# A change to a kernel

A Trainium2 kernel in raw Bass. Each change is traced through the code before it is run; then its result is given, and at the end why.

## The inputs

From the reference program:

~~~python
D_MODEL = 1024
BATCH = 1
SEQ = 1024
DEPTH = 2
CHUNK = 64
Q_BLOCK = 128
N_MIXERS = 2
BRANCH_WIDTH = D_MODEL
IN_WIDTH = 4 * BRANCH_WIDTH
SB_HEADS = 16
SB_HEAD_DIM = BRANCH_WIDTH // SB_HEADS
DIFF_HEADS = 8
DIFF_HEAD_DIM = BRANCH_WIDTH // (2 * DIFF_HEADS)
N_DIFF_LAYERS = DEPTH // N_MIXERS
ALIBI_MAX_EXP = 8.0
RMS_EPS = 1e-6
NEG_INF = -1e30
kernel_name = "hybrid_stickbreak_diffattn_adaln_trunk"
_drawn_inputs = setup_inputs
def setup_inputs(seed: int = 0) -> dict:
    key = jax.random.key(seed)
    ks = jax.random.split(key, 12)
    d = D_MODEL
    f = jnp.float32
    x = jax.random.normal(ks[0], (BATCH, SEQ, d), f)
    c = jax.random.normal(ks[1], (BATCH, d), f)
    w_ada = jax.random.normal(ks[2], (DEPTH, d, 3 * d), f) * (0.5 * d ** -0.5)
    b_ada = jax.random.normal(ks[3], (DEPTH, 3 * d), f) * 0.01
    g_pre = 1.0 + 0.1 * jax.random.normal(ks[4], (DEPTH, d), f)
    g_post = 1.0 + 0.1 * jax.random.normal(ks[5], (DEPTH, d), f)
    w_in = jax.random.normal(ks[6], (DEPTH, d, IN_WIDTH), f) * d ** -0.5
    w_out = jax.random.normal(ks[7], (DEPTH, BRANCH_WIDTH, d), f) * BRANCH_WIDTH ** -0.5
    diff_lambda = 0.1 * jax.random.normal(ks[8], (N_DIFF_LAYERS, 4, DIFF_HEAD_DIM), f)
    diff_subln = 1.0 + 0.1 * jax.random.normal(ks[9], (N_DIFF_LAYERS, 2 * DIFF_HEAD_DIM), f)
    return {"x": x, "c": c, "w_ada": w_ada, "b_ada": b_ada, "g_pre": g_pre, "g_post": g_post,
            "w_in": w_in, "w_out": w_out, "diff_lambda": diff_lambda, "diff_subln": diff_subln}
def setup_inputs(seed=0):
    import zlib
    import numpy as np
    out = dict(_drawn_inputs(seed))
    spreads = {}
    factors = {'b_ada': 3.234}
    for name, (base, spread) in spreads.items():
        noise = np.random.default_rng([zlib.crc32(name.encode()), seed]).standard_normal(out[name].shape)
        drawn = base * np.exp(spread * noise) if base else spread * noise
        out[name] = __import__('jax').numpy.asarray(drawn.astype(out[name].dtype))
    for name, factor in factors.items():
        out[name] = (out[name] * factor).astype(out[name].dtype)
    return out
~~~

## The kernel

This version passes the check below. Parts that the changes do not touch are left out, as marked.

~~~python
import math
import concourse.bass as bass
from concourse import mybir
F32 = mybir.dt.float32
F32R = mybir.dt.float32r
BF16 = mybir.dt.bfloat16
I32 = mybir.dt.int32
ALU = mybir.AluOpType
ACT = mybir.ActivationFunctionType
AX = mybir.AxisListType
P = 128
D = 1024
S = 1024
KT = D // P
NT = S // P
HALF = 512
PAIRS = D // P
HD = 64
GW = 2 * P
NG = NT // 2
# ... lines 21 to 26 left out
AHEAD = NT // 2
MULS = 3
GROUP = MULS * KT
KB = 1024
def done(n):
    return CREDIT + 1 + n
# ... lines 33 to 35 left out
def shares(total, weights):
    whole, acc, cut = sum(weights), 0, [0]
    for w in weights:
        acc += w
        cut.append(round(total * acc / whole))
    return list(zip(cut[:-1], cut[1:]))
def schedule(z, qk, v, lags):
    steps = range(len(z))
    def end(parts, group):
# ... lines 45 to 51 left out
def trunk(nc, x, c, w_ada, b_ada, g_pre, g_post, w_in, w_out, diff_lambda, diff_subln, out):
# ... lines 53 to 89 left out
    at = [204.125]
# ... lines 91 to 109 left out
    m["pm"] = [nc.alloc_psum_tensor(f"bank{i}", [P, HALF], F32) for i in range(8)]
    assert base + at[0] * KB <= nc.sbuf_usable_end, (base + at[0] * KB, nc.sbuf_usable_end)
    proj = [Projection(nc, m, w_in[layer], "sd"[layer]) for layer in range(DEPTH)]
    proj[0].unloaded = 16
    pro = Prologue(nc, m, sb, proj[0], dict(x=x, c=c, w_ada=w_ada, b_ada=b_ada, g_pre=g_pre, g_post=g_post,
                                            diff_lambda=diff_lambda, diff_subln=diff_subln))
    outp = [OutProjection(nc, m, sb, 0, (6, 7, 4, 5, 2, 3, 0, 1))]
# ... lines 117 to 126 left out
class Prologue:
    PIECE = 4 * P
    OPS = KT + 1
    LOW = KT // 2
    LINKS = 3 * 2
    T = ((0, 1), (6, 7), (0, 1), (6, 7), (6, 7), (4, 1), (6, 7), (4, 1))
    WARM = (24, 12)
    ACC = ((3, 4), (0, 1), (6, 7))
    ROWS = ((0, KT), (KT, 3 * KT * DEPTH), (7 * KT, KT * DEPTH), (9 * KT, KT * DEPTH), (11 * KT, 1))
    N_ROWS = 11 * KT + 1
    def __init__(self, nc, m, sb, proj, inputs):
        self.nc, self.m, self.proj, self.inputs = nc, m, proj, inputs
# ... lines 139 to 156 left out
        def sem(name):
            return nc.alloc_semaphore("p_" + name)
# ... lines 159 to 170 left out
        self.hi_done, self.full_done = sem("h_hi_done"), sem("h_full_done")
        self.lo_done = sem("h_lo_done")
# ... lines 173 to 177 left out
    def sync(self, sp):
# ... lines 179 to 181 left out
        def ada(i, h):
            at = (0, D, self.PIECE, D + self.PIECE)[i]
            ks = slice(h * self.LOW, (h + 1) * self.LOW)
# ... lines 185 to 224 left out
    def scalar(self, act):
        nc, m, st = self.nc, self.m, self.m["stat"]
        inputs = self.inputs
        rows = (inputs["c"].rearrange("b (k p) -> (b k) p", p=P), inputs["b_ada"].rearrange("l (k p) -> (l k) p", p=P),
                inputs["g_pre"].rearrange("l (k p) -> (l k) p", p=P), inputs["g_post"].rearrange("l (k p) -> (l k) p", p=P),
                inputs["diff_subln"])
        for (at, n), source in zip(self.ROWS, rows):
# ... lines 232 to 300 left out
    def vector(self, dve):
# ... lines 302 to 335 left out
        def columns(batch):
            ks = slice(batch * self.LOW, (batch + 1) * self.LOW)
# ... lines 338 to 363 left out
        rows = [self.vec_t[:, at:at + n] for at, n in self.ROWS]
# ... lines 365 to 485 left out
        self.nc, self.m, self.layer = nc, m, layer
        self.hi_done = nc.alloc_semaphore(f"{tag}_h_hi_done")
# ... lines 488 to 520 left out
class Projection:
    def __init__(self, nc, m, w_in, tag):
# ... lines 523 to 525 left out
        self.hi_done = nc.alloc_semaphore(f"{tag}_w_hi_done")
        self.lo_done = nc.alloc_semaphore(f"{tag}_w_lo_done")
        self.group_done = nc.alloc_semaphore(f"{tag}_group_done")
# ... lines 529 to 562 left out
    def multiply(self, pe, pair, first, last, modulation=None, freed=None):
        m, nc = self.m, self.nc
        for n in range(first, last):
            group, i = divmod(n, GROUP)
            kind, half = divmod(group, 2)
            k, part = divmod(i, MULS)
            if (modulation and kind == 0) or (freed and kind == 3):
                k, j = divmod(n - 2 * kind * GROUP, 2 * MULS)
                half, part = divmod(j, MULS)
                i = k * MULS + part
            s = kind % 2
            if i == 0:
                if half == 0:
                    pe.wait_ge(self.hi_done, done(4 * pair + kind))
                    pe.wait_ge(self.lo_done, done(4 * pair + kind))
                if kind == 0:
                    pe.wait_ge(self.sz_done, done(2 * (pair - 1) + half))
                else:
                    pe.wait_ge(self.u_done, done(6 * pair + 2 * (kind - 1) + half))
            if modulation and kind == 0 and part == 0:
                modulation.ready(pe, k)
            w = (m["w_hi"], m["w_hi"], m["w_lo"])[part][s]
            h = (m["h_hi"], m["h_lo"], m["h_hi"])[part]
            mm = nc.tensor.matmul(self.bank[half][:, :], w[:, k, :], h[:, k, half * HALF:(half + 1) * HALF],
                                  start=(i == 0), stop=(i == GROUP - 1))
            if i == GROUP - 1:
                mm.then_inc(self.group_done, 1)
            elif freed and kind == 3 and half == 1 and part == MULS - 1 and k % 2:
                mm.then_inc(freed, 1)
    def keep(self, engine, pair, kind, half, pack, bank=None):
# ... lines 593 to 604 left out
class Packing:
    def __init__(self, nc, m, tag):
        self.nc, self.m = nc, m
        self.hi_done = nc.alloc_semaphore(f"{tag}_pack_hi_done")
        self.lo_done = nc.alloc_semaphore(f"{tag}_pack_lo_done")
        self.key_lo_done = nc.alloc_semaphore(f"{tag}_key_lo_done")
    def rows(self, h):
        return slice(HD * h, HD * h + HD), slice(HD - HD * h, 2 * HD - HD * h)
    def hi(self, act, n):
# ... lines 614 to 616 left out
        self.nc.scalar.activation(dst[other if n >= 4 else own, :], src[own, :], ACT.Copy).then_inc(self.hi_done, 1)
    def key_lo(self, dve, pair, h):
        own, _ = self.rows(h)
        dve.wait_ge(self.hi_done, done(6 * pair + 2 + h))
        self.nc.vector.tensor_tensor(self.m["k_lo"][h][own, :], self.m["uk"][own, :],
                                     self.m["k_hi"][h][own, :].bitcast(F32),
                                     ALU.subtract).then_inc(self.key_lo_done, 1)
    def lo(self, dve, pair, n):
# ... lines 625 to 627 left out
        if n < 2:
            dve.wait_ge(self.hi_done, done(6 * pair + n))
            v.tensor_tensor(m["q"][h][other, :], m["uq"][own, :], m["q"][h][own, :].bitcast(F32),
                            ALU.subtract).then_inc(self.lo_done, 1)
# ... lines 632 to 638 left out
class HeadPacking(Packing):
    def hi(self, act, n):
        h, part = divmod(n, 3)
# ... lines 642 to 644 left out
        self.nc.scalar.activation(dst[other if part == 2 else own, :], src[own, :], ACT.Copy).then_inc(self.hi_done, 1)
    def lo(self, dve, pair, n):
        h, part = divmod(n, 2)
        own, other = self.rows(h)
        m, v = self.m, self.nc.vector
        dve.wait_ge(self.hi_done, done(6 * pair + 3 * h + part))
        if part == 0:
            v.tensor_tensor(m["q"][h][other, :], m["uq"][own, :], m["q"][h][own, :].bitcast(F32),
                            ALU.subtract).then_inc(self.lo_done, 1)
        else:
            v.tensor_tensor(m["k_lo"][h][own, :], m["uk"][own, :], m["k_hi"][h][own, :].bitcast(F32),
                            ALU.subtract).then_inc(self.key_lo_done, 1)
# ... lines 657 to 661 left out
class OutProjection:
    def __init__(self, nc, m, sb, layer, order, before=None):
        self.nc, self.m, self.layer, self.order = nc, m, layer, order
        self.parked = [sb(f"o{layer}_parked{t}", [P, D], F32, 96 + 4 * t) for t in range(AHEAD)]
        self.y_hi = [sb(f"o{layer}_ahead_hi{s}", [P, KT, P], F32R, 112 + 8 * s) for s in range(2)]
        self.y_lo = [sb(f"o{layer}_ahead_lo{s}", [P, KT, P], F32R, 116 - 8 * s) for s in range(2)]
        self.bank = m["pm"][6:8]
        if before:
            self.gate_stored, self.weights_in = before.gate_stored, before.weights_in
# ... lines 671 to 676 stand in the diff
        self.gate_stored = sem("gate_stored")
        self.weights_in = [sem(f"w_loaded{k}") for k in range(KT // 2)]
# ... lines 679 to 684 stand in the diff
        for k in range(0, KT, 2):
            if freed:
                sp.wait_ge(*freed(k // 2))
            sp.dma_start(self.m["wo_raw"][:, k:k + 2, :], w_out[k * P:(k + 2) * P, :]
                         .rearrange("(k p) f -> p k f", p=P)).then_inc(self.weights_in[k // 2], 16)
    def weights_hi(self, act, k):
        act.wait_ge(self.weights_in[k // 2], 16 * self.layer + 16)
        self.nc.scalar.activation(self.m["wo_hi"][:, k, :], self.m["wo_raw"][:, k, :],
                                  ACT.Copy).then_inc(self.weights_hi_done, 1)
    def weights_lo(self, engine, k):
        engine.wait_ge(self.weights_hi_done, KT * self.layer + k + 1)
        engine.tensor_tensor(self.m["wo_lo"][:, k, :], self.m["wo_raw"][:, k, :],
                             self.m["wo_hi"][:, k, :].bitcast(F32), ALU.subtract).then_inc(self.weights_lo_done, 1)
    def products(self, t, h):
# ... lines 699 to 740 stand in the diff
        self.tiles = [(h, 2 * gg + j) for h, gg in groups for j in range(2)]
        self.ch = [len(widths(i)) for _, i in self.tiles]
        self.at = [sum(self.ch[:t]) for t in range(len(self.tiles))]
        self.chunks = sum(self.ch)
    def first(self, h):
        return [head for head, _ in self.tiles].index(h)
# ... lines 747 to 753 stand in the diff
    NB = NCH + 2
    LAG = 3
    VALUES = LAG + 1
    STEPS = TILES + LAG + 1
    GROUPS = 2 * NG
    L, T, O = m["pm"][0:3], m["pm"][3:5], m["pm"][5]
    assert NCH % 3 == 0 and NB % 2 == 0 and LAST.chunks == NCH
# ... lines 761 to 785 left out
    WORK = shares(8 * GROUP, [max(0.0, STEP - c) for c in COST])
    END = [next(s for s in range(TILES) if WORK[s][1] >= (g + 1) * GROUP) for g in range(8)]
    Z_AT = [[half for half in range(2) if END[half] == s] for s in range(TILES)] + [[]] * (STEPS - TILES)
    U_AT = [[divmod(g, 2) for g in range(6) if END[2 + g] == s] for s in range(TILES)]
# ... lines 790 to 794 left out
    LAST_Z = shares(2 * GROUP, [1] * 4 + [0] * (STEPS - 4))
    LAST_Z_AT = [[0, 1] if s == 3 else [] for s in range(STEPS)]
    LAST_ADA_AT = {s: k for k, s in enumerate(range(4, 12))}
    LAST_ADA_GROUP = 4
# ... lines 799 to 806 stand in the diff
    turned, hi_done, lo_done = sem("turned"), sem("hi_done"), sem("lo_done")
    o_done, part_done, y_done = sem("o_done"), sem("part_done"), sem("y_done")
    zsig, summed = sem("zsig"), sem("summed")
    ada_in, ada_summed, ada_done, ada_kept = sem("ada_loaded"), sem("ada_summed"), sem("ada_done"), sem("ada_kept")
    chain, gate_turned, gate_kept = sem("chain"), sem("gate_turned"), sem("gate_kept")
    z_freed = sem("z_freed")
    gate_rows_sb = m["vectors"]
    pack = HeadPacking(nc, m, "s")
    def batch(p, t):
        return of(p).at[t] + (2 if t > 0 else 0)
    def value_batch(p, b):
        return NB * p + of(p).ch[0] + b
# ... lines 819 to 831 left out
    with nc.Block() as block:
        @block.sync
        def _(sp):
# ... lines 835 to 838 left out
            def ada(p, *ks):
                layer, at = (1, (p - 1) * HALF) if not isinstance(p, int) else (0, 2 * D + (0 if p else HALF))
# ... lines 841 to 864 left out
        def _(pe):
# ... lines 866 to 894 left out
            def values(p, g):
                h, gg = of(p).groups[g]
                pe.wait_ge(lo_done, done(last_batch(p, 2 * g + 1)))
                pe.wait_ge(y_done, done(GROUPS * p + g - 1))
# ... lines 899 to 921 left out
            def share(p, s, project, part):
                def cut(f, l):
                    c = f + (l - f) // (4 if s == VALUES else 2)
                    return ((f, c), (c, l))[part]
                if not project:
                    f, l = cut(*LAST_Z[s])
                    proj.multiply(pe, p, 6 * GROUP + f, 6 * GROUP + l, freed=z_freed)
                    outp.multiply(pe, *cut(*MULTIPLY[s]), proj)
                    return
                f, l = cut(*WORK[s])
                z = 2 * GROUP
                proj.multiply(pe, p, 6 * GROUP + min(f, z), 6 * GROUP + min(l, z))
                proj.multiply(pe, p + 1, max(f, z) - z, max(l, z) - z)
            def turn_gates():
                pe.wait_ge(chain, 4)
                pe.wait_ge(y_done, done(GROUPS * PAIRS - 3))
                nc.tensor.transpose(O[0:DEPTH * KT, 3 * P:4 * P], m["gate_col"][:, :],
                                    m["ident"][:, :]).then_inc(gate_turned, 1)
            def pair(p, first, project):
                for s in range(TILES if project else STEPS):
# ... lines 942 to 964 left out
        def _(act):
# ... lines 966 to 979 left out
            def weights_hi(p, t):
                i = of(p).tiles[t][1]
                for n, (k0, w) in enumerate(widths(i)):
                    b = batch(p, t) + n
                    act.wait_ge(turned, done(NB * p + b))
                    if n == 0:
                        act.wait_ge(o_done, done(GROUPS * p + t // 2 - 1))
                    c0 = (t % 2) * P
                    dst = m["wt_hi"][:, k0 // P:(k0 + w) // P, c0:c0 + P]
                    nc.scalar.activation(dst, T[b % 2][:, 0:w].rearrange("p (j q) -> p j q", q=P),
                                         ACT.Copy).then_inc(hi_done, 1)
            def other_part(p, g):
                h = of(p).groups[g][0]
                own, other = slice(HD * h, HD * h + HD), slice(HD - HD * h, 2 * HD - HD * h)
                act.wait_ge(o_done, done(GROUPS * p + g))
                act.wait_ge(summed, done(GROUPS * p + g - 1))
                nc.scalar.activation(m["o_part"][own, :], O[other, 0:GW], ACT.Copy).then_inc(part_done, 1)
            def z_gate(p, half):
                y = m["y"][:, :, :].rearrange("r k t -> r (k t)")
                act.wait_ge(proj.group_done, done(8 * p + 6 + half))
                nc.scalar.activation(y[:, bass.ds(p * S + half * HALF, HALF)], proj.bank[half][:, :],
                                     ACT.Sigmoid).then_inc(zsig, 1)
            def values_hi(p):
                for b in range(2):
                    act.wait_ge(turned, done(value_batch(p, b)))
                    act.wait_ge(o_done, done(GROUPS * p - 1))
                    t3 = value_bank(p, b)[:, :].rearrange("p (j d) -> p j d", d=P)
                    nc.scalar.activation(m["v"][0][:, 4 * b:4 * b + 4, 0:HD], t3[:, :, 0:HD], ACT.Copy)
                    nc.scalar.activation(m["v"][1][:, 4 * b:4 * b + 4, HD:P], t3[:, :, HD:P],
                                         ACT.Copy).then_inc(hi_done, 1)
            def pack_hi(p, n):
# ... lines 1011 to 1016 left out
                pack.hi(act, n)
            def keep_u(p, kind, half, bank=None):
                if kind == 2:
                    act.wait_ge(turned, done(NB * (p - 1) + LOOP.ch[0] + half))
                proj.keep(act, p, kind, half, pack, bank)
            def pair(p, first, project):
                for s in range(TILES if project else STEPS):
                    for t in () if project else AHEAD_AT[s]:
                        act.wait_ge(y_done, done(GROUPS * p + LAST.groups.index((1, outp.order[t] // 2))))
# ... lines 1026 to 1031 stand in the diff
                        other_part(q, g)
                    for q, t in tiles(p, s, first):
                        weights_hi(q, t)
                    for half in (Z_AT if project else LAST_Z_AT)[s]:
# ... lines 1036 to 1038 left out
                    for n in () if first else HI_OWN.get(s, ()):
# ... lines 1040 to 1062 left out
        def _(dve):
# ... lines 1064 to 1067 left out
            def scan(p, t):
                i = of(p).tiles[t][1]
                at = S - P * (i + 1)
                dve.wait_ge(gates, done(NCH * p + of(p).at[t] + of(p).ch[t] - 1))
                keep = m["keep"][KEEP[t]][:, at:S][:, ::-1]
                nc.vector.tensor_tensor_scan(keep, keep, keep, 1.0, ALU.mult, ALU.bypass).then_inc(scanned, 1)
            def weights_lo(p, t):
                i = of(p).tiles[t][1]
                for n, (k0, w) in enumerate(widths(i)):
# ... lines 1077 to 1080 left out
                    nc.vector.tensor_tensor(m["wt_lo"][:, js, c0:c0 + P],
                                            T[b % 2][:, 0:w].rearrange("p (j q) -> p j q", q=P),
                                            m["wt_hi"][:, js, c0:c0 + P].bitcast(F32),
                                            ALU.subtract).then_inc(lo_done, 1)
# ... lines 1085 to 1113 left out
            def finish_ada():
# ... lines 1115 to 1122 left out
                dve.wait_ge(ada_kept, done(PAIRS - 1))
# ... lines 1124 to 1134 left out
            def values_lo(p):
                for b in range(2):
# ... lines 1137 to 1141 left out
                    nc.vector.tensor_tensor(m["v"][1][:, js, 0:HD], t3[:, :, HD:P],
                                            m["v"][1][:, js, HD:P].bitcast(F32), ALU.subtract).then_inc(lo_done, 1)
            def pair(p, first, project):
                for s in range(TILES if project else STEPS):
# ... lines 1146 to 1155 left out
                    for half in (Z_AT if project else LAST_Z_AT)[s]:
                        z_gate(p, half)
                    if not first and s in LO_OWN:
                        pack.lo(dve, p, LO_OWN[s])
                    if project and s in LO_NEXT:
                        pack.lo(dve, p + 1, LO_NEXT[s])
                    if project and s in W_LO_AT:
                        proj.split_lo(nc.vector, p + 1, W_LO_AT[s])
                    ada_at = ADA_AT if project else LAST_ADA_AT
                    if s in ada_at:
                        sum_ada(p, ada_at[s])
# ... lines 1167 to 1172 stand in the diff
                        keep_gates()
            for n in range(4):
                pack.lo(dve, 0, n)
            pair(0, True, True)
            with dve.Fori(1, PAIRS - 1) as p:
                pair(p, False, True)
            pair(PAIRS - 1, False, False)
# ... lines 1180 to 1204 left out
def differential(nc, m, pro, proj, outp, w_out):
# ... lines 1206 to 1209 left out
    NCH = MAPS * sum(BCH)
    NB = sum(BCH) + 2
    LAG = 2
    STEPS = NT + LAG + 1
    L, T, O = m["pm"][0:3], m["pm"][3:5], m["pm"][5]
    RA = 3
    assert NCH % 3 == 0 and NB % 2 == 0
    def ring(t):
        return t % RA
    EARLY = 2
    Z = shares(2 * GROUP, [1] * EARLY + [0] * (STEPS - EARLY))
# ... lines 1221 to 1228 stand in the diff
    logits, biased, negmax, expd = sem("logits"), sem("biased"), sem("negmax"), sem("expd")
    inverse, inverse_lam, weighted = sem("inverse"), sem("inverse_lam"), sem("weighted")
    turned, hi_done, lo_done = sem("turned"), sem("hi_done"), sem("lo_done")
# ... lines 1232 to 1238 stand in the diff
    dist = m["dist"]
    st = m["stat"]
    def col(t, name, n=0):
        at = {"max": 0, "neg": 4, "sum": 6, "inv": 8, "lam": 10}[name]
# ... lines 1243 to 1248 left out
    with nc.Block() as block:
        @block.sync
        def _(sp):
            for kind in range(2, 4):
                proj.load(sp, 0, kind)
# ... lines 1254 to 1261 stand in the diff
                pe.sem_inc(q, CREDIT)
            def score(p, t, n):
                if t == 0 and n == 0:
                    pack.ready(pe, p)
                qs = m["q"][n][:, t * P:(t + 1) * P]
                for c, (k0, w) in enumerate(widths(t)):
                    ch = CAT[t] + n * BCH[t] + c
                    bank = L[ch % 3]
# ... lines 1270 to 1283 left out
            def values(p, g):
                pe.wait_ge(lo_done, done(NB * p + 2 + BAT[2 * g + 1] + BCH[2 * g + 1] - 1))
                pe.wait_ge(log_done, done(NG * p + g - 1))
# ... lines 1287 to 1293 left out
            def sum_squares(p, g):
                pe.wait_ge(o_squared, done(NG * p + g))
                pe.wait_ge(o_kept, done(NG * p + g))
# ... lines 1297 to 1303 left out
                        at = (4 * b + j) * P
                        mm = nc.tensor.transpose(T[b][:, j * P:(j + 1) * P], m["uv"][:, at:at + P], m["ident"][:, :])
                    mm.then_inc(turned, 1)
            def project_share(p, s, project, half):
# ... lines 1308 to 1314 stand in the diff
                        turn_values(p)
                    if s < NT:
                        score(p, s, 0)
                    project_share(p, s, project, 0)
                    if not project:
                        outp.multiply(pe, MULTIPLY[s][0], sum(MULTIPLY[s]) // 2, proj)
                    if s < NT:
                        score(p, s, 1)
                    if s >= 4 and s % 2 == 0:
                        values(p, s // 2 - 2)
                    if LAG <= s < NT + LAG:
                        turn(p, s - LAG)
                    project_share(p, s, project, 1)
                    if not project:
                        outp.multiply(pe, sum(MULTIPLY[s]) // 2, MULTIPLY[s][1], proj)
                    if s >= 4 and s % 2 == 0:
                        sum_squares(p, s // 2 - 2)
            proj.multiply(pe, 0, 0, 6 * GROUP, modulation)
            with pe.Fori(0, PAIRS - 1) as p:
                pair(p, True)
            pair(PAIRS - 1, False)
        @block.scalar
        def _(act):
            for q in (pack.hi_done, expd, hi_done, o_kept, o_squared, log_done, rs_done, zsig, b_scaled,
# ... lines 1339 to 1348 left out
            def scale_second(p, t):
# ... lines 1350 to 1352 left out
                nc.scalar.activation(b, b, ACT.Copy, scale=st[:, lam:lam + 1]).then_inc(b_scaled, 1)
# ... lines 1354 to 1357 left out
            def weights_hi(p, t):
                for n, (k0, w) in enumerate(widths(t)):
                    b = 2 + BAT[t] + n
                    act.wait_ge(turned, done(NB * p + b))
                    if n == 0:
                        act.wait_ge(o_done, done(NG * p + t // 2 - 1))
                    c0 = (t % 2) * P
                    dst = m["wt_hi"][:, k0 // P:(k0 + w) // P, c0:c0 + P]
                    nc.scalar.activation(dst, T[b % 2][:, 0:w].rearrange("p (j q) -> p j q", q=P),
                                         ACT.Copy).then_inc(hi_done, 1)
            def keep_output(p, g):
                act.wait_ge(o_done, done(NG * p + g))
                act.wait_ge(sum_done, done(NG * p + g - 2))
                if g == 0:
                    act.wait_ge(z_gated, done(p))
                else:
                    act.wait_ge(y_done, done(NG * p + g - 2))
                nc.scalar.activation(m["sub_sq"][g % 2][:, :], O[:, 0:GW], ACT.Square).then_inc(o_squared, 1)
                nc.scalar.activation(m["sub_o"][g % 2][:, :], O[:, 0:GW], ACT.Copy).then_inc(o_kept, 1)
            def inverse_root(p, g):
                act.wait_ge(sum_done, done(NG * p + g))
                nc.scalar.activation(m["sub_rs"][0][:, :], O[:, GW:2 * GW], ACT.Ln, scale=1.0 / P,
                                     bias=m["eps"][:, 0:1]).then_inc(log_done, 1)
                act.wait_ge(log_done, done(NG * p + g))
                act.wait_ge(normed, done(NG * p + g - 1))
                nc.scalar.activation(m["sub_rs"][1][:, :], m["sub_rs"][0][:, :], ACT.Exp,
                                     scale=-0.5).then_inc(rs_done, 1)
            def z_gate(p):
                y = m["y"][:, :, :].rearrange("r k t -> r (k t)")[:, bass.ds(p * S, S)]
                act.wait_ge(proj.sz_done, done(2 * p + 1))
                act.wait_ge(y_done, done(NG * p - 1))
                nc.scalar.activation(m["z_sig"][:, :], y, ACT.Sigmoid).then_inc(zsig, 1)
                act.preload_act_table_set("natural_log_exp_and_others")
            def values_hi(p):
                for b in range(2):
                    act.wait_ge(turned, done(NB * p + b))
                    act.wait_ge(o_done, done(NG * p - 1))
                    t3 = T[b][:, :].rearrange("p (j d) -> p j d", d=P)
                    nc.scalar.activation(m["v"][0][:, 4 * b:4 * b + 4, :], t3, ACT.Copy).then_inc(hi_done, 1)
# ... lines 1397 to 1402 left out
            def pair(p, project):
                for s in range(STEPS):
                    for t in () if project else AHEAD_AT[s]:
                        act.wait_ge(y_done, done(NG * p + t // 2))
# ... lines 1407 to 1422 left out
                    if s == EARLY:
                        z_gate(p)
                    if s >= NT and project:
                        for n in ((0, 1, 2, 3), (4, 5), ())[s - NT]:
                            pack_hi(p + 1, n)
                    for kind, half in U_AT[s] if project else ():
# ... lines 1429 to 1436 stand in the diff
            act.wait_ge(pro.lam_sum, 2)
            nc.scalar.activation(m["lam"][:, 6:8], m["lam"][:, 4:6], ACT.Exp).then_inc(pro.lam_exp, 1)
            for kind in range(2):
                for half in range(2):
# ... lines 1441 to 1452 left out
        def _(dve):
# ... lines 1454 to 1458 left out
            dve.wait_ge(dist_done, 1)
            nc.vector.tensor_scalar(m["bias"][:, :], dist[:, :], -slope8, None, ALU.mult).then_inc(table, 1)
            nc.vector.tensor_scalar(m["b"][1][:, :], dist[:, :], slope8, None, ALU.mult).then_inc(table, 1)
            dve.wait_ge(table, 2)
            nc.vector.tensor_tensor(m["bias"][:, :], m["bias"][:, :], m["b"][1][:, :], ALU.min).then_inc(table, 1)
            dve.wait_ge(table, 3)
            nc.vector.memset(m["bias"][0:CHUNK, S - CHUNK:S], NEG).then_inc(table, 1)
            dve.wait_ge(table, 4)
# ... lines 1467 to 1469 left out
            nc.vector.tensor_tensor(lam[:, 0:1], lam[:, 7:8], lam[:, 6:7], ALU.subtract).then_inc(table, 1)
            dve.wait_ge(table, 5)
            nc.vector.tensor_scalar(lam[:, 2:3], lam[:, 0:1], -lam_init, None, ALU.add).then_inc(table, 1)
            nc.vector.tensor_scalar(lam[:, 3:4], lam[:, 1:2], 1.0 - lam_init, None, ALU.mult).then_inc(table, 1)
            dve.wait_ge(table, 7)
# ... lines 1475 to 1513 left out
            def weights_lo(p, t):
                for n, (k0, w) in enumerate(widths(t)):
# ... lines 1516 to 1519 left out
                    nc.vector.tensor_tensor(m["wt_lo"][:, js, c0:c0 + P],
                                            T[b % 2][:, 0:w].rearrange("p (j q) -> p j q", q=P),
                                            m["wt_hi"][:, js, c0:c0 + P].bitcast(F32),
                                            ALU.subtract).then_inc(lo_done, 1)
            def keep_z(p, half):
                y = m["y"][:, :, :].rearrange("r k t -> r (k t)")[:, bass.ds(p * S + half * HALF, HALF)]
                dve.wait_ge(proj.group_done, done(8 * p + 6 + half))
# ... lines 1527 to 1532 left out
            def values_lo(p):
                for b in range(2):
                    dve.wait_ge(hi_done, done(NB * p + b))
                    t3 = T[b][:, :].rearrange("p (j d) -> p j d", d=P)
                    js = slice(4 * b, 4 * b + 4)
                    nc.vector.tensor_tensor(m["v"][1][:, js, :], t3, m["v"][0][:, js, :].bitcast(F32),
                                            ALU.subtract).then_inc(lo_done, 1)
            def pair(p, project):
                for s in range(STEPS):
                    for t in () if project else AHEAD_AT[s]:
                        outp.split_lo(dve, t)
                    if 1 <= s <= NT:
                        invert(p, s - 1)
                    if s < NT:
# ... lines 1547 to 1553 stand in the diff
                    if s == EARLY + 1:
                        z_gate(p)
                    if LAG <= s < NT + LAG:
                        weights_lo(p, s - LAG)
                    if project:
# ... lines 1559 to 1567 stand in the diff
                pair(p, True)
            pair(PAIRS - 1, False)
        @block.gpsimd
        def _(pool):
            for q in (normed, y_done):
                pool.sem_inc(q, CREDIT)
            nc.gpsimd.iota(dist[:, :], pattern=[[-1, S]], base=S - P, channel_multiplier=1).then_inc(dist_done, 1)
            def norm_output(p, g):
                o = m["sub_o"][g % 2][:, :]
                pool.wait_ge(rs_done, done(NG * p + g))
                pool.wait_ge(o_kept, done(NG * p + g))
                nc.gpsimd.tensor_tensor(o, o, m["sub_rs"][1][:, :], ALU.mult).then_inc(normed, 1)
                pool.wait_ge(normed, done(NG * p + g))
# ... lines 1581 to 1583 left out
                nc.gpsimd.tensor_tensor(y, o, y, ALU.mult).then_inc(y_done, 1)
            def pair(p, project):
                for s in range(STEPS):
                    for kind in SPLIT_AT[s] if project else ():
# ... lines 1588 to 1594 stand in the diff
            modulation.gpsimd(pool)
            for kind in range(2, 4):
                proj.split_lo(pool, 0, kind)
            with pool.Fori(0, PAIRS - 1) as p:
                pair(p, True)
            pair(PAIRS - 1, False)
def project_out(nc, m, sb, sems, layer, outp, source, target, gate_rows, next_proj):
    FRESH = NT - AHEAD
    y_hi = [outp.y_hi[0], sb(f"o{layer}_y_hi", [P, KT, P], F32R, 120)]
    y_lo = [outp.y_lo[0], sb(f"o{layer}_y_lo", [P, KT, P], F32R, 124)]
    xt = [sb(f"o{layer}_x{s}", [P, D], F32, 128 + 4 * s) for s in range(2)]
# ... lines 1606 to 1610 left out
    T = [m["pm"][4:6], m["pm"][6:8]]
    gate_in, loaded, stored = sems["gate_loaded"], sems["x_loaded"], sems["stored"]
    hi_done, lo_done, product = outp.hi_done, outp.lo_done, outp.product
# ... lines 1614 to 1625 left out
    def tokens(n):
        return outp.order[n // 2 + (AHEAD if n % 2 else 0)] * P
# ... lines 1628 to 1631 left out
    def rows(n):
        return slice(tokens(n), tokens(n) + P)
# ... lines 1634 to 1636 left out
    with nc.Block() as block:
        @block.sync
        def _(sp):
            for n in range(2):
                sp.dma_start(xt[n][:, :], source[rows(n), :]).then_inc(loaded[n], 16)
            if layer == 0:
                sp.wait_ge(outp.gate_stored, 16)
            sp.dma_start(gate[:, :], gate_rows[layer:layer + 1, :].broadcast_to([P, D])).then_inc(gate_in, 16)
            for n in range(NT):
                sp.wait_ge(added, BEFORE + n + 1)
                sp.dma_start(target[rows(n), :], res[n % 2][:, :]).then_inc(stored[n % 2], 16)
# ... lines 1648 to 1774 left out
        def _(pe):
            def multiply(j):
                pe.wait_ge(lo_done, outp.splits(AHEAD + j))
                for h in range(2):
                    if j >= 2:
                        pe.wait_ge(scaled, 2 * (BEFORE + 2 * (j - 2) + 1) + h + 1)
                    for k in range(KT):
                        for i, (y, w) in enumerate(((y_hi, "wo_hi"), (y_hi, "wo_lo"), (y_lo, "wo_hi"))):
                            mm = nc.tensor.matmul(bank[2 * (j % 2) + h][:, :], y[j % 2][:, k, :],
                                                  m[w][:, k, h * HALF:(h + 1) * HALF],
                                                  start=(k == 0 and i == 0), stop=(k == KT - 1 and i == MULS - 1))
                    mm.then_inc(product, 1)
# ... lines 1787 to 1820 left out
~~~

## The check

Each version is built for the chip and then run in the instruction-level simulator with its race detector on. The run must end, and the outputs must be finite and agree with the reference within bounds. A version can fail by a data race, a semaphore race, a deadlock, NaN or inf, wrong values, a read of memory that it has not written, or a refusal by the build. The simulator fills memory that was never written with NaN and refuses most reads of bytes that still belong to an earlier tile. The race detector takes semaphore waits and drains, with what follows from them, as order. Queue order serves between TensorE's matmuls and transposes, except in the row-tile case below; on another engine it does not order a compute instruction's write after an earlier compute instruction's read, whatever the distance. It also counts as data races, when nothing orders them, two engines on one PSUM bank and 32-partition quadrant, reads included; two matmuls from different row tiles of one tiling mode into one bank and quadrant; and two Pool instructions in which different Q7 cores both read or both write the same 16 partitions, the cores being counted from each operand's start partition. A wait on an engine's compute instruction covers its earlier compute instructions. Most reads of SBUF or PSUM bytes last written under another tensor's name are refused, padding included.

## Change 1, to the kernel above

~~~diff
--- before.py
+++ after.py
@@ -671,6 +671,7 @@
             self.weights_hi_done, self.weights_lo_done = before.weights_hi_done, before.weights_lo_done
             self.hi_done, self.lo_done, self.product, self.kept = (before.hi_done, before.lo_done, before.product,
                                                                    before.kept)
+            self.early_hi, self.early_lo = before.early_hi, before.early_lo
             return
         def sem(name):
             return nc.alloc_semaphore(f"o_{name}")
@@ -679,6 +680,7 @@
         self.weights_hi_done, self.weights_lo_done = sem("w_hi_done"), sem("w_lo_done")
         self.hi_done, self.lo_done = sem("hi_done"), sem("lo_done")
         self.product, self.kept = sem("product"), sem("kept")
+        self.early_hi, self.early_lo = sem("early_hi"), sem("early_lo")
     def tokens(self, t):
         return slice(self.order[t] * P, self.order[t] * P + P)
     def load_weights(self, sp, w_out, freed=None):
@@ -699,42 +701,71 @@
         return done(2 * (NT * self.layer + t) + h)
     def splits(self, t):
         return done(NT * self.layer + t)
+    def rows(self, t):
+        return slice(0 if t else KT - 1, KT)
+    def early_split_hi(self, act, pack):
+        act.wait_ge(pack.lo_done, done(4 * PAIRS - 1))
+        ks = slice(0, KT - 1)
+        self.nc.scalar.activation(self.y_hi[0][:, ks, :], self.m["y"][:, ks, self.tokens(0)],
+                                  ACT.Copy).then_inc(self.early_hi, 1)
+    def early_split_lo(self, dve):
+        dve.wait_ge(self.early_hi, self.layer + 1)
+        ks = slice(0, KT - 1)
+        self.nc.vector.tensor_tensor(self.y_lo[0][:, ks, :], self.m["y"][:, ks, self.tokens(0)],
+                                     self.y_hi[0][:, ks, :].bitcast(F32), ALU.subtract).then_inc(self.early_lo, 1)
     def split_hi(self, act, t):
         if t >= 2:
             act.wait_ge(self.product, self.products(t - 2, 1))
-        self.nc.scalar.activation(self.y_hi[t % 2][:, :, :], self.m["y"][:, :, self.tokens(t)],
+        ks = self.rows(t)
+        self.nc.scalar.activation(self.y_hi[t % 2][:, ks, :], self.m["y"][:, ks, self.tokens(t)],
                                   ACT.Copy).then_inc(self.hi_done, 1)
     def split_lo(self, dve, t):
         dve.wait_ge(self.hi_done, self.splits(t))
-        self.nc.vector.tensor_tensor(self.y_lo[t % 2][:, :, :], self.m["y"][:, :, self.tokens(t)],
-                                     self.y_hi[t % 2][:, :, :].bitcast(F32), ALU.subtract).then_inc(self.lo_done, 1)
+        ks = self.rows(t)
+        self.nc.vector.tensor_tensor(self.y_lo[t % 2][:, ks, :], self.m["y"][:, ks, self.tokens(t)],
+                                     self.y_hi[t % 2][:, ks, :].bitcast(F32), ALU.subtract).then_inc(self.lo_done, 1)
+    EARLY = 2 * MULS * (KT - 1)
     def multiply(self, pe, first, last, proj):
+        L = KT - 1
         for n in range(first, last):
-            group, i = divmod(n, GROUP)
-            t, h = divmod(group, 2)
-            k, part = (i // 2, (0, 2)[i % 2]) if i < 2 * KT else (i - 2 * KT, 1)
-            if n < 2 * KT and i % 2 == 0:
-                pe.wait_ge(self.weights_hi_done, KT * self.layer + k + 1)
-            if n == 2 * KT:
-                pe.wait_ge(self.weights_lo_done, KT * self.layer + KT)
-            if i == 0:
-                if h == 0:
-                    pe.wait_ge(self.lo_done, self.splits(t))
-                if t == 0:
+            if n < self.EARLY:
+                t, (h, i) = 0, divmod(n, MULS * L)
+                k, part = (i // 2, (0, 2)[i % 2]) if i < 2 * L else (i - 2 * L, 1)
+                begin, end = i == 0, False
+                if h == 0 and i < 2 * L and i % 2 == 0:
+                    pe.wait_ge(self.weights_hi_done, KT * self.layer + k + 1)
+                if h == 0 and i >= 2 * L:
+                    pe.wait_ge(self.weights_lo_done, KT * self.layer + KT)
+                if i == 0:
+                    pe.wait_ge(self.early_lo, self.layer + 1)
                     pe.wait_ge(proj.sz_done, done(2 * (PAIRS - 1) + h))
-                else:
+            elif n < 2 * GROUP:
+                t, (h, part) = 0, divmod(n - self.EARLY, MULS)
+                k, begin, end = L, False, part == MULS - 1
+                if n == self.EARLY:
+                    pe.wait_ge(self.weights_hi_done, KT * self.layer + KT)
+                    pe.wait_ge(self.lo_done, self.splits(0))
+            else:
+                group, i = divmod(n, GROUP)
+                t, h = divmod(group, 2)
+                k, part = divmod(i, MULS)
+                begin, end = i == 0, i == GROUP - 1
+                if begin:
+                    if h == 0:
+                        pe.wait_ge(self.lo_done, self.splits(t))
                     pe.wait_ge(self.kept, 2 * (AHEAD * self.layer + t - 1) + h + 1)
             y, w = ((self.y_hi, "wo_hi"), (self.y_hi, "wo_lo"), (self.y_lo, "wo_hi"))[part]
             mm = self.nc.tensor.matmul(self.bank[h][:, :], y[t % 2][:, k, :],
-                                       self.m[w][:, k, h * HALF:(h + 1) * HALF], start=(i == 0), stop=(i == GROUP - 1))
-            if i == GROUP - 1:
+                                       self.m[w][:, k, h * HALF:(h + 1) * HALF], start=begin, stop=end)
+            if end:
                 mm.then_inc(self.product, 1)
     def keep(self, act, t, h):
         act.wait_ge(self.product, self.products(t, h if t < AHEAD - 1 else 1))
         self.nc.scalar.activation(self.parked[t][:, h * HALF:(h + 1) * HALF], self.bank[h][:, :],
                                   ACT.Copy).then_inc(self.kept, 1)
 def ahead(multiplies):
-    return [[divmod(g, 2) for g in range(2 * AHEAD) if f < (g + 1) * GROUP <= l] for f, l in multiplies]
+    ends = [2 * GROUP - MULS, 2 * GROUP] + [(g + 1) * GROUP for g in range(2, 2 * AHEAD)]
+    return [[divmod(g, 2) for g in range(2 * AHEAD) if f < ends[g] <= l] for f, l in multiplies]
 class Order:
     def __init__(self, groups):
         self.groups = groups
@@ -747,7 +778,7 @@
 def stick_breaking(nc, m, pro, proj, outp, w_out, w_ada, gate_rows):
     TILES = 2 * NT
     LOOP = Order([(h, gg) for h in range(2) for gg in (0, 3, 1, 2)])
-    LAST = Order([(0, 3), (1, 3), (0, 2), (1, 2), (0, 1), (1, 1), (0, 0), (1, 0)])
+    LAST = Order([(0, 3), (0, 2), (1, 3), (1, 2), (0, 1), (1, 1), (0, 0), (1, 0)])
     NCH = LOOP.chunks
     def of(p):
         return LAST if isinstance(p, int) and p == PAIRS - 1 else LOOP
@@ -799,8 +830,11 @@
     GATES_AT = 16
     OUT_HI_AT = {2 + k // 2: (k, k + 1) for k in range(0, KT, 2)}
     OUT_LO_AT = {5 + k // 2: (k, k + 1) for k in range(0, KT, 2)}
-    MULTIPLY = shares(AHEAD * 2 * GROUP, [0] * 9 + [1] * (STEPS - 9))
-    AHEAD_AT = [{8: (0,), 9: (1,), 13: (2,), 16: (3,), STEPS - 1: (AHEAD,)}.get(s, ()) for s in range(STEPS)]
+    EARLY_AT = 4
+    MULTIPLY = (shares(OutProjection.EARLY, [0] * 5 + [1] * 4 + [0]) +
+                [(f + OutProjection.EARLY, l + OutProjection.EARLY) for f, l in
+                 shares(AHEAD * 2 * GROUP - OutProjection.EARLY, [1] * (STEPS - 10))])
+    AHEAD_AT = [{10: (0, 1), 12: (2,), 14: (3,), STEPS - 1: (AHEAD,)}.get(s, ()) for s in range(STEPS)]
     def sem(name):
         return nc.alloc_semaphore("s_" + name)
     logits, gates, scanned, weighted = sem("logits"), sem("gates"), sem("scanned"), sem("weighted")
@@ -1026,6 +1060,9 @@
                         outp.split_hi(act, t)
                     if s < TILES:
                         sigmoids(p, s)
+                    if s == EARLY_AT and not project:
+                        act.wait_ge(y_done, done(GROUPS * p - 1))
+                        outp.early_split_hi(act, pack)
                     if s == VALUES:
                         values_hi(p)
                     for q, g in groups(p, s, first):
@@ -1167,6 +1204,9 @@
                     for k in () if project else OUT_LO_AT.get(s, ()):
                         if k % 2 == 0:
                             outp.weights_lo(dve, k)
+                    if s == EARLY_AT and not project:
+                        dve.wait_ge(pack.hi_done, done(6 * PAIRS - 1))
+                        outp.early_split_lo(dve)
                     if s == GATES_AT - 2 and not project:
                         finish_ada()
                     if s == GATES_AT and not project:
@@ -1221,8 +1261,14 @@
     QK = shares(4 * GROUP, [0] * EARLY + [14] + [4 + t for t in range(EARLY + 1, NT)] + [0] * (STEPS - NT))
     V = shares(2 * GROUP, [0] * NT + [1] * (STEPS - NT))
     Z_AT, U_AT, SPLIT_AT = schedule(Z, QK, V, (2, 1, 1))
-    OUT = shares(KT, [0] * 4 + [1] * 3 + [0] * (STEPS - 7))
-    MULTIPLY = shares(AHEAD * 2 * GROUP, [0] * 7 + [1] * (STEPS - 7))
+    LAST_Z_AT = [[0, 1] if s == EARLY - 1 else [] for s in range(STEPS)]
+    OUT_HI_AT = {1 + k // 2: (k, k + 1) for k in range(0, KT, 2)}
+    OUT_LO_AT = {2 + k // 2: (k, k + 1) for k in range(0, KT, 2)}
+    EARLY_AT = 3
+    MULTIPLY = (shares(OutProjection.EARLY, [0] * 4 + [5, 8, 8]) +
+                [(f + OutProjection.EARLY, l + OutProjection.EARLY) for f, l in
+                 shares(AHEAD * 2 * GROUP - OutProjection.EARLY, [3, 4, 4, 4])])
+    assert len(MULTIPLY) == STEPS
     AHEAD_AT = [{7: (0, 1), 8: (2,), 9: (3,), STEPS - 1: (AHEAD,)}.get(s, ()) for s in range(STEPS)]
     def sem(name):
         return nc.alloc_semaphore("d_" + name)
@@ -1232,7 +1278,7 @@
     o_done, o_kept, o_squared, sum_done = sem("o_done"), sem("o_kept"), sem("o_squared"), sem("sum_done")
     log_done, rs_done, normed, y_done = sem("log_done"), sem("rs_done"), sem("normed"), sem("y_done")
     zsig, z_gated, b_scaled = sem("zsig"), sem("z_gated"), sem("b_scaled")
-    dist_done, table = sem("dist_done"), sem("table")
+    dist_done, table, z_freed = sem("dist_done"), sem("table"), sem("z_freed")
     halved, seen = sem("halved"), sem("seen")
     pack = Packing(nc, m, "d")
     modulation = Modulation(nc, m, 1, "d")
@@ -1254,8 +1300,8 @@
             with sp.Fori(0, PAIRS - 1) as p:
                 for kind in range(4):
                     proj.load(sp, p + 1, kind)
-            sp.wait_ge(proj.group_done, done(8 * PAIRS - 1))
-            outp.load_weights(sp, w_out)
+            outp.load_weights(sp, w_out, lambda n: (z_freed, n + 1) if n + 1 < KT // 2
+                              else (proj.group_done, done(8 * PAIRS - 1)))
         @block.tensor
         def _(pe):
             for q in (proj.group_done, logits, turned, o_done, sum_done):
@@ -1308,7 +1354,8 @@
                 for of, (f, l), at in ((p, Z[s], 6 * GROUP), (p + 1, QK[s], 0), (p + 1, V[s], 4 * GROUP)):
                     if project or at == 6 * GROUP:
                         mid = f + (l - f) // 2
-                        proj.multiply(pe, of, at + (f, mid)[half], at + (mid, l)[half])
+                        proj.multiply(pe, of, at + (f, mid)[half], at + (mid, l)[half],
+                                      freed=None if project else z_freed)
             def pair(p, project):
                 for s in range(STEPS):
                     if s == 1:
@@ -1429,8 +1476,11 @@
                         keep_u(p + 1, kind, half)
                     for t, h in () if project else ahead(MULTIPLY)[s]:
                         outp.keep(act, t, h)
-                    for k in () if project else range(*OUT[s]):
+                    for k in () if project else OUT_HI_AT.get(s, ()):
                         outp.weights_hi(act, k)
+                    if s == EARLY_AT and not project:
+                        act.wait_ge(y_done, done(NG * p - 1))
+                        outp.early_split_hi(act, pack)
                 inverse_root(p, NG - 1)
             modulation.scalar(act)
             act.preload_act_table_set("natural_log_exp_and_others")
@@ -1547,7 +1597,7 @@
                         add_bias(p, s)
                     if 1 <= s <= NT:
                         combine(p, s - 1)
-                    for half in Z_AT[s]:
+                    for half in (Z_AT if project else LAST_Z_AT)[s]:
                         keep_z(p, half)
                     if s == 1:
                         values_lo(p)
@@ -1559,9 +1609,11 @@
                         if s >= NT:
                             for n in ((0, 1), (2, 3), ())[s - NT]:
                                 pack.lo(dve, p + 1, n)
-                    for k in () if project else range(*OUT[s]):
+                    for k in () if project else OUT_LO_AT.get(s, ()):
                         if k % 2 == 0:
                             outp.weights_lo(dve, k)
+                    if s == EARLY_AT and not project:
+                        outp.early_split_lo(dve)
             for n in range(4):
                 pack.lo(dve, 0, n)
             with dve.Fori(0, PAIRS - 1) as p:
@@ -1588,7 +1640,7 @@
                         proj.split_lo(pool, p + 1, kind)
                     if s >= 5 and s % 2 == 1:
                         norm_output(p, (s - 5) // 2)
-                    for k in () if project else range(*OUT[s]):
+                    for k in () if project else OUT_LO_AT.get(s, ()):
                         if k % 2:
                             outp.weights_lo(pool, k)
                 norm_output(p, NG - 1)
~~~

### Trace

1. The hunks in order.
   - `OutProjection.__init__`: semaphores `early_hi`, `early_lo`, shared from layer 0 to layer 1.
   - `rows`, `early_split_hi`, `early_split_lo`: for t = 0, `k` slices 0..6 of `y_hi[0]`/`y_lo[0]` are split early; `split_hi`/`split_lo` do slice 7 for t = 0.
   - `multiply`: the first `EARLY` = 2·3·7 = 42 matmuls cover k 0..6 of both halves, the next 6 cover k = 7, then whole groups. `ahead` gets new end points.
   - `LAST` order of groups in the stick-breaking layer.
   - `EARLY_AT = 4`, `MULTIPLY`, `AHEAD_AT` in `stick_breaking`; calls on the scalar and vector queues at s = 4.
   - `differential`: `LAST_Z_AT`, `OUT_HI_AT`, `OUT_LO_AT`, `EARLY_AT = 3`, `MULTIPLY`, semaphore `z_freed`, piecewise `load_weights`, `freed` to `proj.multiply`, and the calls.

2. Does the new `multiply` cover each product once? For n < 42, h = n // 21, i = n % 21. With L = 7, i < 14 gives k = i // 2 with part 0 or 2; i = 14..20 gives k = 0..6, part 1. n = 42..47 gives h = (n-42) // 3, k = 7, parts 0..2. n = 48 gives group 2, so t = 1, h = 0. Start flags fall at n = 0 and n = 21, in different banks (`bank[0]`, `bank[1]`), so neither clears the other's bits. Stop and `product` fall at n = 44 and 47. All 24 products per half occur, with two increments for t = 0 as before.

3. Does `ahead` agree? `ends` is [45, 48, 72, 96, ...]; the exclusive end after n = 44 is 45 = 2·24-3, and after 47 is 48. It matches.

4. MULTIPLY lengths. In `stick_breaking`, TILES = 16, LAG = 3, STEPS = 20. The first list has 5+4+1 = 10 entries and the second 10, so 20. In `differential`, STEPS = 8+2+1 = 11; the lists have 4+3 = 7 and 4 entries, 11, as the new assert demands.

5. Does `LAST` keep each group, and the chunk count? It still holds every (h, gg) with h in 0..1 and gg in 0..3, so `LAST.chunks == NCH` holds. The change swaps entries 1 and 2 only.

6. The early split, scalar side, at s = 4 of the last pair of `stick_breaking`. The queue meets `act.wait_ge(y_done, done(GROUPS * p - 1))`, which with p = 7 asks for the last group of pair 6; that finishes from the preceding pair's work. Then `early_split_hi` does `act.wait_ge(pack.lo_done, done(4 * PAIRS - 1))`. Here PAIRS = 8 and `done(n)` is `CREDIT + 1 + n`, so the target is CREDIT + 32. Who raises `pack.lo_done` 32 times?

7. In this layer `pack = HeadPacking(nc, m, "s")`. Its `lo` is printed in part: `h, part = divmod(n, 2)`; `part == 0` ends in `.then_inc(self.lo_done, 1)`, and the `else`, as far as printed, ends in `.then_inc(self.key_lo_done, 1)`. By the printed lines, for n = 0: head 0, part 0, `lo_done`. n = 1: `key_lo_done`. n = 2: head 1, part 0, `lo_done`. n = 3: `key_lo_done`. That is two increments of `lo_done` a pair.

8. How often is `lo` called? Pair 0 gets `for n in range(4): pack.lo(dve, 0, n)`; later pairs get their n from `LO_NEXT` (for p + 1) and `LO_OWN` (for p). The tables are left out, but each n names one packing, and the waits of `lo` (`6 * pair + 3 * h + part`) index one run per n and pair. Over eight pairs `lo_done` rises by 16. The initial credit is contained in `done`, so it does not help: the final value is CREDIT + 16 at most, against CREDIT + 32.

9. Could another instruction raise it? The local semaphore `lo_done` in `stick_breaking` is a different one, `sem("lo_done")`, allocated as `s_lo_done`, while this is `s_pack_lo_done`. `key_lo` in the base class raises `key_lo_done` as well. Lines 657 to 661 after `lo` in `HeadPacking` are left out; the printed body of `lo` is complete for each part, and nothing printed adds a third or fourth increment. The layer 1 pack has its own semaphores under tag "d" and runs later.

10. What follows from the stall? The scalar queue is in order, so the `ACT.Copy` into `y_hi[0]` never starts and neither do `values_hi` or `sigmoids` of s = 5. `early_lo` waits on `early_hi >= 1` on the vector queue, which stops too. The tensor queue reaches s = 5 and waits on the gates or on `early_lo`. Nothing outside this ring can raise `pack.lo_done`, since its only producer is the vector queue, whose packings are at most 16 in all. This is not a matter of timing.

11. Vector side at s = 4: `dve.wait_ge(pack.hi_done, done(6 * PAIRS - 1))` asks for 48. `HeadPacking.hi` raises `hi_done` once for each of 6 n per pair, so 48 is right. The factor 6 for hi is correct; the factor 4 for lo counts the calls, not the increments.

12. `differential`, `Packing`: `n < 2` raises `lo_done`; the rest of `lo` is in lines 632 to 638, left out, so the count there stays open. Layer 1 comes after layer 0 in any case.

13. `z_freed` in `differential`: `multiply` with `freed` raises it at half 1, part 2, k = 1, 3, 5, three times; k = 7 raises `group_done`. `load_weights` waits 1, 2, 3 and then `done(8 * PAIRS - 1)`. The counts meet, and no credit is mixed in. `LAST_Z_AT` keeps both halves at s = 1, where Z's two shares end, so the vector engine waits for matmuls that need nothing later from it.

14. Pool's odd `weights_lo` at s = 2 may come before the projection's end; whether `wo_lo` shares bytes with live operands depends on left-out layout lines, so nothing is concluded.

15. Weighing. The products, flags, step tables and `z_freed` counts agree. The wait of step 6 asks for twice the increments that the printed `HeadPacking.lo` can give, on every schedule, in the first layer to run. The forecast is that the scalar queue blocks at s = 4 of the last stick-breaking pair and the run never ends. What remains open is only an unseen increment in the left-out lines.

Verdict before the run: it deadlocks (chance of passing: 9 in 100).

### Result

The version deadlocked.

~~~text
DeadlockException: Deadlock detected!
simulate(): machine quiescent with 20 timeline(s) still parked — deadlock:
  core 0 I-2196: parked on SemWait { wait: SyncWait { sync_type: semaphore, id: 164, ant_name: Some("o_w_lo_done"), wait_mode: sem_ge_imm, wait_value: Some(8), wait_reg: None }, receive_overhead_ns: 29 }
  core 0 I-338: parked on SemWait { wait: SyncWait { sync_type: semaphore, id: 204, ant_name: Some("s_ada_summed"), wait_mode: sem_ge_imm, wait_value: Some(91), wait_reg: None }, receive_overhead_ns: 0 }
  core 0 I-3588: parked on SemWait { wait: SyncWait { sync_type: semaphore, id: 195, ant_name: Some("s_turned"), wait_mode: sem_ge_imm, wait_value: Some(223), wait_reg: None }, receive_overhead_ns: 4 }
  core 0 I-4610: parked on SemWait { wait: SyncWait { sync_type: semaphore, id: 196, ant_name: Some("s_hi_done"), wait_mode: sem_ge_imm, wait_value: Some(223), wait_reg: None }, receive_overhead_ns: 7 }
  core 0 I-4899: parked on SemWait { wait: SyncWait { sync_type: semaphore, id: 193, ant_name: Some("s_scanned"), wait_mode: sem_ge_imm, wait_value: Some(152), wait_reg: None }, receive_overhead_ns: 35 }
[cut]
~~~

## Trying a fix

Not steps 6 to 10: `o_w_lo_done` at 8 is the tensor queue's wait in `multiply`, n = 14, past `early_lo`, so `pack.lo_done` got there, likely through left-out increments. The shares 0..10, 10..21 put n = 14 in s = 6's first part, while `OUT_LO_AT` splits k = 6, 7 at s = 8. Scalar waits on `s_turned` 223, vector on `s_hi_done` 223, the same batch, likely transposed after that part: a ring. The rest is cut. `differential` repeats it: n = 14 at s = 5, splits at s = 5. The k = 7 tail is also too tight: n = 48 needs `kept` for n = 44, parked later in the same step. A repair must place each need a step after its producer; part 1 goes last, since counts from two engines cannot name k.

~~~diff
--- before.py
+++ after.py
@@ -730,12 +730,13 @@
         for n in range(first, last):
             if n < self.EARLY:
-                t, (h, i) = 0, divmod(n, MULS * L)
-                k, part = (i // 2, (0, 2)[i % 2]) if i < 2 * L else (i - 2 * L, 1)
-                begin, end = i == 0, False
-                if h == 0 and i < 2 * L and i % 2 == 0:
+                late, i = divmod(n, 4 * L)
+                t, (h, i) = 0, divmod(i, L if late else 2 * L)
+                k, part = (i, 1) if late else (i // 2, (0, 2)[i % 2])
+                begin, end = not late and i == 0, False
+                if not late and h == 0 and part == 0:
                     pe.wait_ge(self.weights_hi_done, KT * self.layer + k + 1)
-                if h == 0 and i >= 2 * L:
+                if n == 4 * L:
                     pe.wait_ge(self.weights_lo_done, KT * self.layer + KT)
-                if i == 0:
+                if begin:
                     pe.wait_ge(self.early_lo, self.layer + 1)
                     pe.wait_ge(proj.sz_done, done(2 * (PAIRS - 1) + h))
@@ -832,8 +833,8 @@
     OUT_LO_AT = {5 + k // 2: (k, k + 1) for k in range(0, KT, 2)}
     EARLY_AT = 4
-    MULTIPLY = (shares(OutProjection.EARLY, [0] * 5 + [1] * 4 + [0]) +
+    MULTIPLY = (shares(OutProjection.EARLY, [0] * 5 + [1] * 4 + [2]) +
                 [(f + OutProjection.EARLY, l + OutProjection.EARLY) for f, l in
-                 shares(AHEAD * 2 * GROUP - OutProjection.EARLY, [1] * (STEPS - 10))])
-    AHEAD_AT = [{10: (0, 1), 12: (2,), 14: (3,), STEPS - 1: (AHEAD,)}.get(s, ()) for s in range(STEPS)]
+                 shares(AHEAD * 2 * GROUP - OutProjection.EARLY, [0, 1] + [3] * (STEPS - 12))])
+    AHEAD_AT = [{10: (0, 1), 12: (2,), 15: (3,), STEPS - 1: (AHEAD,)}.get(s, ()) for s in range(STEPS)]
     def sem(name):
         return nc.alloc_semaphore("s_" + name)
@@ -1266,7 +1267,7 @@
     OUT_LO_AT = {2 + k // 2: (k, k + 1) for k in range(0, KT, 2)}
     EARLY_AT = 3
-    MULTIPLY = (shares(OutProjection.EARLY, [0] * 4 + [5, 8, 8]) +
+    MULTIPLY = (shares(OutProjection.EARLY, [0] * 4 + [1, 1, 4]) +
                 [(f + OutProjection.EARLY, l + OutProjection.EARLY) for f, l in
-                 shares(AHEAD * 2 * GROUP - OutProjection.EARLY, [3, 4, 4, 4])])
+                 shares(AHEAD * 2 * GROUP - OutProjection.EARLY, [1, 8, 8, 8])])
     assert len(MULTIPLY) == STEPS
     AHEAD_AT = [{7: (0, 1), 8: (2,), 9: (3,), STEPS - 1: (AHEAD,)}.get(s, ()) for s in range(STEPS)]
~~~

In `stick_breaking` n = 28, the first use of `wo_lo`, falls at s = 9, after the last split at s = 8; in `differential` at s = 6, in the second part, after s = 5. The tail ends at n = 47 in s = 11 and s = 7, and n = 48 starts a step later, after `keep`. Every product still occurs once and both banks start once. The risk is a data race over the early buffers, or a left-out wait, that the deadlock hid. Chance of passing: 66 in 100.

The patched version passed the check.

The pass confirms that the cycle is gone; a chip did not run it. The patch cures the fault by schedule, adding no wait, and mends `differential` too. The early `wo_lo` products now run at s = 9 and s = 6, and the split of t = 3 moves to s = 15. That the tail "is also too tight" guessed at the scalar queue's left-out lines; no run tested it alone. The place of the transposes in `stick_breaking` is in left-out lines too. In `differential` the printed `pair` has `turn` after the first share, but the first run stopped before that layer.

The try's "must place each need a step after its producer" is too strict. In the passing version n = 42 of `differential` waits at s = 7 for splits that open s = 7. A producer in the same step serves if nothing ahead of it in its queue needs a later instruction of the tensor queue.

## Why change 1 failed

The deciding rule comes from the code: a queue that blocks in order cannot wait for work that depends on its own later instructions. Before the change `MULTIPLY` began at s = 9 and s = 7, so the wait at n = 2·KT fell after the last splits, at s = 8 and s = 6. A chip would hang too; the Trainium skill names an unsatisfiable set of semaphore waits as a usual cause of hangs.

The trace in hindsight. The forecast of a deadlock was right. The cause was wrong: steps 6 to 10 decided it on `pack.lo_done`.

Step 8's "CREDIT + 16 at most" and step 10's "never starts" are false. The early split had run, and it comes after the `pack.lo_done` wait, so the count did reach CREDIT + 32. With this fall step 8's "rises by 16", step 10's "at most 16 in all", step 11's claim that the factor 4 "counts the calls, not the increments", and step 15's scalar queue that "blocks at s = 4". If each n runs once a pair, left-out lines raise the count as well. If those lines stand in `lo`, step 7's "two increments of `lo_done` a pair" and step 9's "complete for each part" are false too, and step 15's "twice the increments" holds only of the printed lines. How the count is reached lies in lines left out, on which steps 8 and 9 rested.

Step 10's "waits on the gates or on `early_lo`" is false: the wait was `o_w_lo_done`. Its vector queue, "which stops too" at `early_hi`, had passed that wait, and the reason given for `values_hi` and `sigmoids` not starting falls as well.

Step 15's "step tables" that "agree" is false. Step 4 checked only list lengths; the step of each n was not compared with the step of the last lo split. So step 15's "What remains open is only an unseen increment" is false as well.

To carry over. When a change re-times instructions over pipeline steps, place each wait in its step, and within the step, and compare it with the place of the last instruction that it awaits. If that instruction stands in its own queue behind a wait that only a later instruction of the waiting queue can satisfy, directly or through other queues, the queues form a cycle, even within one step.
